# A change to a kernel

A Trainium2 kernel in raw Bass. Each change is traced through the code before it is run; then its result is given, and at the end why.

## The inputs

From the reference program:

~~~python
D_MODEL = 1024
BATCH = 1
SEQ = 512
DEPTH = 2
CHUNK = 64
N_META = 16
N_A_LAYERS = DEPTH // 2
N_B_LAYERS = DEPTH - N_A_LAYERS
D_RNN = 3 * D_MODEL // 2
N_LRU_BLOCKS = 16
LRU_BLOCK = D_RNN // N_LRU_BLOCKS
LRU_C = 8.0
CONV_A_WIDTH = 4
N_FOX_HEADS = 16
FOX_HEAD_DIM = D_MODEL // N_FOX_HEADS
Q_BLOCK = 128
D_FF = ((8 * D_MODEL // 3 + 255) // 256) * 256
CONV_F_WIDTH = 3
DN_ALPHA = (2 * DEPTH) ** 0.25
DN_BETA = (8 * DEPTH) ** -0.25
LN_EPS = 1e-5
SSD_D_INNER = D_MODEL
SSD_HEADDIM = 64
SSD_HEADS = SSD_D_INNER // SSD_HEADDIM
SSD_GROUPS = 2
SSD_STATE = 128
SSD_CONV = 5
SSD_CHUNK = 128
MLSTM_D = D_MODEL
MLSTM_HEADS = 8
MLSTM_HEADDIM = MLSTM_D // MLSTM_HEADS
MLSTM_CHUNK = 128
GLA_HEADS = 4
GLA_DK = D_MODEL // 2
GLA_DV = D_MODEL
GLA_HEAD_DK = GLA_DK // GLA_HEADS
GLA_HEAD_DV = GLA_DV // GLA_HEADS
GLA_RANK = 16
GLA_TAU = 16.0
GLA_CHUNK = 64
FFN_DIM = 11 * D_MODEL // 4
FFN_CONV = 3
NORM_EPS = 1e-6
SSD_XBC = SSD_D_INNER + 2 * SSD_GROUPS * SSD_STATE
def setup_inputs(seed=0):
    out = dict(first_inputs(seed))
    for name, value in second_inputs(seed + 1).items():
        if name != "x":
            out[name + "_2"] = value
    return out
def setup_inputs(seed=0):
    import zlib
    import numpy as np
    out = dict(_drawn_inputs(seed))
    spreads = {}
    factors = {'a_b_r': 25.186, 'a_b_i': 8.0, 'ab_ig_bias_2': 8.0}
    for name, (base, spread) in spreads.items():
        noise = np.random.default_rng([zlib.crc32(name.encode()), seed]).standard_normal(out[name].shape)
        drawn = base * np.exp(spread * noise) if base else spread * noise
        out[name] = jnp.asarray(drawn.astype(out[name].dtype))
    for name, factor in factors.items():
        out[name] = (out[name] * factor).astype(out[name].dtype)
    return out
~~~

## The kernel

This version passes the check below. Parts that the changes do not touch are left out, as marked.

~~~python
from contextlib import ExitStack
import concourse.bass as bass
from concourse import mybir
import numpy as np
F32 = mybir.dt.float32
ALU = mybir.AluOpType
ACT = mybir.ActivationFunctionType
AXX = mybir.AxisListType.X
ds = bass.ds
P = 128
D = 1024
KD = D // P
META = 16
SEQ = 512
T1 = META + SEQ
T2 = SEQ
# ... lines 17 to 20 left out
NF = DFF // P
SLOTS = 4
BUFS = 4
# ... lines 24 to 26 left out
UNITS = {}
# ... lines 28 to 33 left out
N_UNITS = _u
COLS = {}
# ... lines 36 to 61 left out
        self.eng, self.sem, self.n, self.at = eng, sem, 0, 0
# ... lines 63 to 66 left out
    def loop(self, i, per, begin=0):
        self.n -= begin * per
        self.start, self.per, self.begin = self.n, per, begin
        self.at = i * per
    def end(self, trips):
        assert self.n - self.start == self.per, ("per", self.n - self.start)
        self.n += (trips - 1 + self.begin) * self.per
        self.at = 0
def build(nc, x_t, units, cols, gate_w2, out):
    ctx = ExitStack()
    with ctx:
# ... lines 78 to 81 left out
        X = sb("residual", [P, KD, T1])
        Z = sb("stream", [P, KD, T1])
        A = sb("acts", [P, NF, T1])
        W = sb("w_ring", [P, SLOTS, KD, P])
        PAR = sb("params", [P, N_COLS])
        ID = sb("identity", [P, P])
        ONES = sb("ones", [P, P])
        MEANW = sb("mean_weights", [P, 3, P])
# ... lines 90 to 94 left out
        SMALL = sb("small", [P, 192])
        SCR = sb("scratch", [P, 20200])
        PS = ctx.enter_context(nc.psum_tensor("psum", [P, 8, 512], F32))
        PSF = PS[:, :, :].rearrange("p b c -> p (b c)")
        SQ_AT = 0
        def scratch(at, *shape):
            n = int(np.prod(shape))
            v = SCR[:, at:at + n]
            if len(shape) == 2:
                v = v.rearrange("p (a b) -> p a b", a=shape[0])
            if len(shape) == 3:
                v = v.rearrange("p (a b c) -> p a b c", a=shape[0], b=shape[1])
            return v
        def ps_tile(bank, T, rows=P):
# ... lines 109 to 113 left out
        def col(name, k=0, rows=P):
            if isinstance(k, int):
                return PAR[0:rows, COLS[name] + k:COLS[name] + k + 1]
            return PAR[0:rows, ds(k + COLS[name], 1)]
# ... lines 118 to 120 left out
        tile_free = sem("tile_free")
# ... lines 122 to 133 left out
        def S(name):
            if name not in sems:
                sems[name] = sem(name)
            return sems[name]
# ... lines 138 to 166 left out
        def product_done(i, b, p, q, before=0):
# ... lines 168 to 170 left out
        def copy_done(i, b, n, q, before=0):
            return i * 8 + (8 * (b + 1 - before) + 2 * (n - 1) + q + 1)
        def add_done(i, b, what, q, before=0):
# ... lines 174 to 198 left out
        TILES = {}
# ... lines 200 to 220 left out
        def fox_pe(pe, unit, buffer_free, gemm, gemm_tokens, h):
# ... lines 222 to 225 left out
            with pe.Fori(0, KD) as i:
                def tile(j):
                    buffer_free("fox", i, 4, j, 4)
                    s = unit(UNITS["fox"], i, 4, j)
                    if j == 2:
                        chunks = [(1, 0, 0, META)] + [(0, P * q, META + P * q, P) for q in range(4)]
                        gemm_tokens(bank(j), s, h, chunks).then_inc(tile_full, 1)
                    else:
                        gemm(bank(j), [(s, 0, KD)], h, T1).then_inc(tile_full, 1)
# ... lines 235 to 277 left out
                for n, (ch, hh) in enumerate(STEPS):
# ... lines 279 to 283 left out
                    for kb in range(ch + 1):
                        ks, kn = CH[kb]
                        dst = PS[0:kn, 1, 0:qn] if kb == 0 else PS[0:kn, 0, P * (kb - 1):P * (kb - 1) + qn]
# ... lines 287 to 297 left out
        def fox_act(act, c, full):
            full("fox_f", 0, 0, 0)
            nc.scalar.activation(sv(fx_x[0:16, :], T1), ps_tile(2 * (TILES["fox_f"] % 4), T1, 16), ACT.Identity,
                                 bias=col("fox_fb", 0, 16)).then_inc(tile_free, 1)
# ... lines 302 to 306 left out
            with act.Fori(0, KD) as i:
# ... lines 308 to 321 left out
                def scaled(n):
# ... lines 323 to 327 left out
                    nc.scalar.activation(fx_o[0:qn, 64 * hh:64 * hh + 64], PS[0:qn, 2, 64 * hh:64 * hh + 64], ACT.Copy,
                                         scale=fx_rs[0:qn, n % 4:n % 4 + 1]).then_inc(S("fx_on"), 1)
                for n, (ch, hh) in enumerate(STEPS):
# ... lines 331 to 336 left out
                    nc.scalar.activation(fx_p[0:qn, n % 2, 0:ke], PSF[0:qn, base:base + ke], ACT.Exp, bias=fx_nm[0:qn, n % 2:n % 2 + 1],
                                         accum_out=fx_sum[0:qn, n % 2:n % 2 + 1]).then_inc(S("fx_exp"), 1)
# ... lines 339 to 396 left out
        NC4 = T2 // P
# ... lines 398 to 422 left out
        def quarters(ap):
            return ap.rearrange("p (j c) -> p j c", j=NC4)
# ... lines 425 to 447 left out
            def tile(name, t):
                buffer_free(name, 0, 0, t, 2)
                s = unit(UNITS[name], 0, 0, t)
                gemm((TILES[name] + t) % 2, [(s, 0, KD)], h, T2).then_inc(tile_full, 1)
# ... lines 452 to 595 left out
        def ssd_act(act, c, full):
# ... lines 597 to 605 left out
            def silu(q):
                act.wait_ge(S("sd_conv"), q + 1)
                if q < 4:
                    dst = sd_b[:, q, :] if q < 2 else sd_c[:, q - 2, :]
# ... lines 610 to 654 left out
            for hd in range(16):
# ... lines 656 to 658 left out
                for d in range(2):
                    for j in range(NC4):
                        at = T2 * d + P * j
                        fall = a.activation(sd_e[:, hd % 2, at:at + P], PS[:, 2 + 2 * (hd % 2) + d, P * j:P * j + P], ACT.Relu,
                                            bias=mx_cs[:, j, 32 * d + hd:32 * d + hd + 1], scale=-1.0)
# ... lines 664 to 678 left out
        def conv_rest(dve, c, b, w0, signal):
            w = lambda k: PAR[:, w0 + k:w0 + k + 1]
            for k in range(1, 5):
                ins = nc.vector.scalar_tensor_tensor(out=sd_y[:, b, :], in0=sd_xp[:, b, k:k + T2], scalar=w(k), in1=sd_y[:, b, :],
# ... lines 683 to 686 left out
        def ssd_dve(dve, c, log1p_of_exp):
# ... lines 688 to 702 left out
            for d in range(2):
                cols_ = slice(32 * d, 32 * d + 16)
                ins = v.scalar_tensor_tensor(out=la[:, :, cols_], in0=dt_cols[:, :, cols_], scalar=-1.0, in1=over(mx_nega[:, 16 * d:16 * d + 16], 16),
                                             op0=ALU.mult, op1=ALU.mult)
            ins.then_inc(S("mx_la"), 1)
            for q in range(12):
                dve.wait_ge(S("sd_tap"), q + 1)
                conv_rest(dve, c, q % 2, COLS["ab_conv"] + 6 * (8 + q if q < 4 else q - 4), "sd_conv")
                if q == 4:
# ... lines 712 to 714 left out
                    for d in range(2):
                        ins = v.tensor_tensor(g_cols[:, :, 32 * d:32 * d + 8], x[:, :, 32 * d + 24:32 * d + 32], mx_cs[:, :, 32 * d + 16:32 * d + 24],
                                              ALU.subtract)
                    ins.then_inc(S("mx_g"), 1)
                if q == 6:
                    for g in range(2):
                        dve.wait_ge(S("sd_cbp"), g + 1)
                        for d, keep in ((0, LOWER), (1, UPPER)):
                            v.tensor_tensor(quarters(sd_cbm[:, g, d, :]), quarters(PS[:, 2 + g, :]), over(keep[:, :], P), ALU.mult).then_inc(S("sd_cbm"), 1)
# ... lines 724 to 730 left out
            for d in range(2):
                own = slice(32 * d, 32 * d + 8)
                ins = v.tensor_tensor(fl_cols[:, :, own], quarters(PS[:, 5, 0:256])[:, :, own], mx_cs[:, :, 32 * d + 16:32 * d + 24], ALU.add)
            ins.then_inc(S("mx_fm"), 1)
# ... lines 735 to 742 left out
            def state(n):
# ... lines 744 to 754 left out
                v.tensor_tensor(now, now, psum, ALU.add).then_inc(S("sd_h"), 1)
# ... lines 756 to 769 left out
            def with_dt(p):
# ... lines 771 to 775 left out
                for d in range(2):
                    at = 32 * d + 2 * p
                    ins = v.tensor_tensor(four(sd_xdt[p % 2][:, d, :, :]), four(sd_xt[:, :, P * p:P * p + P]),
                                          dt_cols[:, :, at:at + 2].rearrange("p j (h o) -> p j h o", o=1).to_broadcast([P, NC4, 2, 64]), ALU.mult)
                ins.then_inc(S("sd_xdt"), 1)
# ... lines 781 to 784 left out
            def output(p):
# ... lines 786 to 788 left out
                dve.wait_ge(tile_free, BUFS + TILES["ssd"] + 8 + p + 1)
                v.tensor_tensor(y, y, A[:, 8 + p, 0:T2], ALU.mult).then_inc(S("sd_out"), 1)
# ... lines 791 to 799 left out
        def ssd_norm(dve, c):
            v = nc.vector
            for g in range(2):
                dve.wait_ge(S("sd_std"), g + 1)
                c(v.reciprocal(sd_rms[:, g, :], sd_rms[:, g, :]))
                for k in range(4 * g, 4 * g + 4):
                    v.scalar_tensor_tensor(out=A[:, k, 0:T2], in0=A[:, k, 0:T2], scalar=col("ssd_norm", k), in1=sd_rms[:, g, :],
                                           op0=ALU.mult, op1=ALU.mult).then_inc(S("sd_norm"), 1)
        def ssd_pool(pool, c):
            g_ = nc.gpsimd
            c(g_.tensor_tensor(sd_sel[0:48, :], ID[0:48, 0:16], ID[0:48, 32:48], ALU.add))
            g_.tensor_tensor(AFTER, UPPER[:, :], ID[:, :], ALU.subtract)
            g_.tensor_tensor(PRIOR, LOWER[:, :], ID[:, :], ALU.subtract)
            g_.tensor_copy(SD_PICK, sd_sel[0:48, :].rearrange("p (h o) -> p h o", o=1).to_broadcast([48, 16, P])).then_inc(S("sd_consts"), 1)
# ... lines 814 to 817 left out
        def mlstm_tile(pe, unit, buffer_free, gemm, gemm_tokens, h, i, j):
            buffer_free("mlstm", i, 4, j, 2)
            s = unit(UNITS["mlstm"], i, 4, j)
            bank = (TILES["mlstm"] + j) % 2
# ... lines 822 to 825 left out
        def mlstm_pe(pe, unit, buffer_free, gemm, gemm_tokens, h):
            tile = lambda i, j: mlstm_tile(pe, unit, buffer_free, gemm, gemm_tokens, h, i, j)
            def head(i, more):
# ... lines 829 to 835 left out
                pe.wait_ge(tile_free, i * 4 + (BUFS + TILES["mlstm"] + 2))
# ... lines 837 to 848 left out
                pe.wait_ge(tile_free, i * 4 + (BUFS + TILES["mlstm"] + 4))
# ... lines 850 to 861 left out
                for t in range(NC4):
                    mm = nc.tensor.transpose(PS[:, 2, P * t:P * t + P], ml_h[:, t, :], ID[:, :])
                mm.then_inc(S("ml_ot"), 1)
            with pe.Fori(0, 7) as i:
# ... lines 866 to 869 left out
        def mlstm_act(act, c, full):
            a = nc.scalar
            act.wait_ge(S("ml_ones"), 1)
            with act.Fori(0, 8) as i:
                bank = lambda j: (TILES["mlstm"] + j) % 2
                full("mlstm", i, 4, 0)
                a.activation(ml_q, PS[:, bank(0), :], ACT.Copy).then_inc(tile_free, 1)
                full("mlstm", i, 4, 1)
                a.activation(ml_k, PS[:, bank(1), :], ACT.Copy, scale=float(P) ** -0.5).then_inc(tile_free, 1)
                for q in range(8):
# ... lines 880 to 882 left out
                    a.activation(ml_d[:, d, j, lo:hi], ml_d[:, d, j, lo:hi], ACT.Exp).then_inc(S("ml_exp"), 1)
                full("mlstm", i, 4, 2)
                a.activation(ml_v[:, :, 0:P], PS[:, bank(2), :].rearrange("p (j c) -> p j c", j=4), ACT.Copy).then_inc(tile_free, 1)
                full("mlstm", i, 4, 3)
                a.activation(ml_o, PS[:, bank(3), :].rearrange("p (j c) -> p j c", j=4), ACT.Sigmoid).then_inc(tile_free, 1)
                for t in range(NC4):
                    act.wait_ge(S("ml_h"), i * 4 + (t + 1))
                    a.activation(ml_sq, ml_h[:, t, :], ACT.Square, accum_out=ml_ss[:, t:t + 1]).then_inc(S("ml_sum"), 1)
                    act.wait_ge(S("ml_sum"), i * 4 + (t + 1))
                a.activation(ml_ss, ml_ss, ACT.Sqrt, bias=SMALL[:, 181:182], scale=1.0 / P).then_inc(S("ml_std"), 1)
                act.wait_ge(S("ml_ot"), i + 1)
                a.activation(A[:, i + 8, 0:T2], PS[:, 2, :], ACT.Copy, scale=col("mlstm_norm", i)).then_inc(S("ml_out"), 1)
        def mlstm_dve(dve, c):
            v = nc.vector
            v.memset(ml_v[:, :, P:P + 1], 1.0).then_inc(S("ml_ones"), 1)
            def head(i, first):
                for q in range(8):
# ... lines 900 to 903 left out
                    v.tensor_scalar(ml_d[:, d, j, lo:hi], PS[:, 2 + d, lo:hi], g_cols[:, j, ds(i + 32 * d, 1)], 0.0,
                                    ALU.add, ALU.min).then_inc(S("ml_arg"), 1)
# ... lines 906 to 913 left out
                for t in range(NC4):
# ... lines 915 to 918 left out
                    for d in range(2):
                        c(v.scalar_tensor_tensor(out=ml_ad[:, d:d + 1], in0=ml_nd[:, d:d + 1], scalar=fl_cols[:, t, ds(i + 32 * d, 1)],
                                                 in1=den[d], op0=ALU.max, op1=ALU.max))
                    c(v.reciprocal(ml_ad, ml_ad))
                    c(v.tensor_scalar(ml_h[:, t, :], PS[:, bank, 0:P], ml_ad[:, 0:1], None, ALU.mult))
                    c(v.scalar_tensor_tensor(out=ml_h[:, t, :], in0=PS[:, bank, 256:256 + P], scalar=ml_ad[:, 1:2], in1=ml_h[:, t, :],
                                             op0=ALU.mult, op1=ALU.add))
                    v.tensor_tensor(ml_h[:, t, :], ml_h[:, t, :], ml_o[:, t, :], ALU.mult).then_inc(S("ml_h"), 1)
                dve.wait_ge(S("ml_std"), i + 1)
                c(v.reciprocal(ml_ss, ml_ss))
                for t in range(NC4):
                    ins = v.tensor_scalar(ml_h[:, t, :], ml_h[:, t, :], ml_ss[:, t:t + 1], None, ALU.mult)
                    if t < NC4 - 1:
                        c(ins)
                ins.then_inc(S("ml_hn"), 1)
            head(0, True)
            with dve.Fori(1, 8) as i:
                c.loop(i, 4 * (1 + 2 + 1 + 2) + 1 + 3, begin=1)
                head(i, False)
            c.end(7)
        def mlstm_pool(pool, c):
            pool.wait_ge(S("sd_out"), 8)
            with pool.Fori(0, 8) as i:
                pool.wait_ge(S("ml_bcast"), i + 1)
                nc.gpsimd.tensor_tensor(ml_m[0:40, :], ML_NEG_M[0:40, :], sd_sel[0:40, ds(i, 1)].to_broadcast([40, T2]), ALU.mult).then_inc(S("ml_rm"), 1)
                for q in range(8):
                    j, d = divmod(q, 2)
                    pool.wait_ge(S("ml_exp"), i * 8 + (q + 1))
                    own = ml_d[:, d, j, P * j:P * j + P]
                    nc.gpsimd.tensor_tensor(own, own, (LOWER, UPPER)[d][:, :], ALU.mult).then_inc(S("ml_mask"), 1)
# ... lines 949 to 959 stand in the diff
        GSTEPS = [[(0, q, q + 1) for q in range(NG - 1)], [(1, q, q - 1) for q in range(NG - 1, 0, -1)]]
        GSTEPS = [s for pair in zip(*GSTEPS) for s in pair]
        NST = len(GSTEPS)
        def gl_rows(ch):
            return slice(GC * (ch % 2), GC * (ch % 2) + GC)
        def gla_pe(pe, unit, buffer_free, gemm, gemm_tokens, h):
            pe.wait_ge(tile_free, BUFS + TILES["gla_pre"])
            s = unit(UNITS["gla_pre"], 0, 0, 0)
            gemm(TILES["gla_pre"] % 2, [(s, 0, KD)], h, T2, 0, 48, ready=lambda k: when("glain", "x", k + 1)).then_inc(tile_full, 1)
            def tile(t):
# ... lines 970 to 989 stand in the diff
                    for j in range(NC4):
                        mm = nc.tensor.transpose(PS[:, 4 + d, P * j:P * j + P], gl_ke[:, d, P * j:P * j + P], ID[:, :])
                    mm.then_inc(S("gl_kp"), 1)
                for d in range(2):
                    for ch in range(NG):
# ... lines 995 to 1075 stand in the diff
            for d, at in ((0, 0), (1, GC - 1)):
                c(v.memset(gl_reset[:, d, :].rearrange("p (a b) -> p a b", b=GC)[:, :, at:at + 1], 0.0))
            for d, keep in ((0, LOWER), (1, UPPER)):
# ... lines 1079 to 1129 stand in the diff
            for q in range(4):
                sp.dma_start(X[:, 2 * q:2 * q + 2, :], x_t[:, 2 * q:2 * q + 2, :]).then_inc(x_loaded[q], 16)
            sp.dma_start(PAR[:, :], cols).then_inc(loaded, 16)
            for b in range(1, SLOTS):
                sp.dma_start(W[:, b, :, :], units[b]).then_inc(w_full[b], 16)
            sp.dma_start(gl_w2[:, :], gate_w2).then_inc(w2_loaded, 16)
            for n in range(SLOTS, N_UNITS):
                sp.wait_ge(*slot_left(n - SLOTS))
                sp.dma_start(W[:, n % SLOTS, :, :], units[n]).then_inc(w_full[n % SLOTS], 16)
            sp.wait_ge(*when("ffn3", "x", KD))
            sp.dma_start(out, X[:, :, META:T1]).then_inc(out_done, 16)
            sp.wait_ge(out_done, 16)
        @block.tensor
        def _(pe):
            def unit(base, i, per, j):
                u = base + j
                slot = u % SLOTS
                if isinstance(i, int):
                    pe.wait_ge(w_full[slot], 16 * ((u + i * per) // SLOTS + 1))
                else:
                    pe.wait_ge(w_full[slot], i * (16 * (per // SLOTS)) + 16 * (u // SLOTS + 1))
                return slot
            def buffer_free(name, i, per, j, bufs):
                pe.wait_ge(tile_free, i * per + (TILES[name] + j + 1 + BUFS - bufs))
            def gemm(bank, slots, rhs, T, m0=0, m1=P, last=True, ready=None):
                for slot, first, count in slots:
# ... lines 1156 to 1166 left out
            def gemm_tokens(bank, slot, h, chunks):
                for b, c, t, rows in chunks:
                    for k in range(KD):
                        mm = nc.tensor.matmul(PS[0:rows, bank + b, c:c + P], h(k)[:, t:t + rows], W[:, slot, k, :],
                                              start=(k == 0), stop=(k == KD - 1))
                        if k == 0 and (b, c, t, rows) == chunks[-1]:
# ... lines 1173 to 1180 left out
            def quads(i, b, u0, h, T, chunk, src, ready=None):
                H = T // 2
                for p, q in PRODUCTS:
# ... lines 1184 to 1216 left out
                    for k in range(h):
                        if ready and q == 0 and p in (1, 2):
                            pe.wait_ge(*ready(k + (h if p == 2 else 0)))
                        mm = nc.tensor.matmul(out, weights(k), moving(k), start=(p in (1, 2, 5) and k == 0), stop=(k == h - 1),
                                              skip_group_check=(p != 2))
                    mm.then_inc(q_product, 1)
            def down(name, u0, b, chunk, T):
                for c, count in enumerate(KS[name]):
                    with pe.Fori(0, 2) as i:
                        quads(i, b + 2 * c, u0 + KD * c, count // 2, T, chunk + c, lambda k, t, e, c=c: A[:, KD * c + k, t:e])
            def projection(name, T):
                pe.wait_ge(tile_free, BUFS + TILES[name])
                down(name, UNITS[name], BODIES[name], CHUNKS[name], T)
            def norm(name, T, centred, summed=False):
                if centred:
                    pe.wait_ge(tile_free, BUFS + {"lru": TILES["ffn0"], "ffn0": TILES["fox_f"], "fox": TILES["ffn1"], "ffn1": TILES["ssd_pre"]}[name])
                    pe.wait_ge(*when(name, "zsum", KD - 1))
                    for b, t, n in parts(T):
                        mm = nc.tensor.matmul(PS[:, b, 0:n], MEANW[:, 0, :], NORM_MU[:, t:t + n], start=True, stop=True)
                    mm.then_inc(shared("mean", name), 1)
                if summed:
                    pe.wait_ge(tile_free, BUFS + {"mix": TILES["ffn2"], "ffn2": TILES["gla_pre"], "gla": TILES["ffn3"], "ffn3": TILES["end"]}[name])
                    pe.wait_ge(*when(name, "sqsum", KD - 1))
                    nc.tensor.matmul(PS[:, 2, 0:T], MEANW[:, 0, :], NORM_MU[:, 0:T], start=True, stop=True).then_inc(shared("var", name), 1)
                    return
                for k in range(KD):
                    pe.wait_ge(*when(name, "sq", k + 1))
                    for b, t, n in parts(T):
                        mm = nc.tensor.matmul(PS[:, 2 + b, 0:n], MEANW[:, 0, :], A[:, k, t:t + n], start=(k == 0), stop=(k == KD - 1))
                mm.then_inc(shared("var", name), 1)
            def ffn(n, T, h, before):
                name = f"ffn{n}"
                normed = lambda k: when(before, "x", k + 1)
                pe.wait_ge(tile_free, BUFS + TILES[name])
                with pe.Fori(0, NF // 2) as i:
# ... lines 1252 to 1257 left out
            with pe.Fori(0, 4) as i:
# ... lines 1259 to 1310 left out
        def _(act):
            c = Chain(act, s_act)
            credit(act, "ml_out")
            act.sem_inc(tile_free, BUFS)
            act.sem_inc(q_copied, 8)
            def full(name, i, per, j):
                act.wait_ge(tile_full, i * per + (TILES[name] + j + 1))
            def copies(i, b, T):
                H = T // 2
                for n, p, what in ((1, 1, "11"), (2, 6, "12"), (3, 7, "22")):
                    for q in range(2):
                        act.wait_ge(q_product, product_done(i, b, p, q))
                        act.wait_ge(q_added, add_done(i, b, what, q, before=1))
                        nc.scalar.activation(kept(q, n, H), quad_bank(q, p, H), ACT.Copy).then_inc(q_copied, 1)
            def down(name, b, T):
                H = T // 2
                for c in range(len(KS[name])):
                    with act.Fori(0, 2) as i:
                        copies(i, b + 2 * c, T)
                        for q in range(2):
                            act.wait_ge(q_product, product_done(i, b + 2 * c, 4, q))
                            act.wait_ge(q_added, add_done(i, b + 2 * c, "12", q, before=1))
                            nc.scalar.activation(kept(q, 4, H), quad_bank(q, 4, H), ACT.Copy).then_inc(q_copied, 1)
# ... lines 1334 to 1336 left out
            def squares(name, T):
                if T == T2:
                    norm_of = {"mix_out": "mix", "gla_out": "gla"}.get(name, name)
                    for k in range(KD):
                        act.wait_ge(q_added, z_ready(norm_of, k))
                        nc.scalar.activation(scratch(SQ_AT, KD, T2)[:, k, :], Z[:, k, 0:T2], ACT.Square).then_inc(shared("sq", norm_of), 1)
            def norm(name, T, src, centred, ready, ready_n, eps):
                if centred:
                    act.wait_ge(*when(name, "mean", 1))
                    nc.scalar.activation(sv(NORM_MU[:, 0:T], T), ps_tile(0, T), ACT.Copy).then_inc(shared("mu", name), 1)
                spare = 96 + NORMS.index(name)
                nc.scalar.activation(SMALL[:, spare:spare + 1], SMALL[:, eps:eps + 1], ACT.Sqrt)
                for k in range(KD if ready else 0):
                    act.wait_ge(ready, ready_n(k))
                    nc.scalar.activation(A[:, k, 0:T], src(k), ACT.Square).then_inc(shared("sq", name), 1)
                act.wait_ge(*when(name, "var", 1))
                nc.scalar.activation(sv(NORM_R[:, 0:T], T), ps_tile(2, T), ACT.Sqrt, bias=SMALL[:, eps:eps + 1]).then_inc(shared("std", name), 1)
                if centred:
                    for k in range(KD):
                        act.wait_ge(*when(name, "sc", k + 1))
                        nc.scalar.activation(X[:, k, :], Z[:, k, :], ACT.Identity, bias=bias_col(name, k)).then_inc(shared("x", name), 1)
            def bias_col(name, k):
                return {"lru": col("ln1_b", k), "ffn0": col("ln2_b", k), "fox": col("ln1_b", 8 + k), "ffn1": col("ln2_b", 8 + k)}[name]
            def ffn(n, T):
# ... lines 1361 to 1363 left out
                par = COLS[name]
                nc.scalar.activation(SMALL[:, 110 + n:111 + n], SMALL[:, 182:183], ACT.Gelu_apprx_tanh)
                act.wait_ge(*when(name, "pad", 1))
                with act.Fori(0, NF // 2) as i:
                    copies(i, b, T)
                    def tap(j):
                        w0 = 16 * i + (par + 8 * (j // 2) + 4 * (j % 2))
                        nc.scalar.activation(y[:, j, 0:T], xp[:, j, 0:T], ACT.Identity, bias=PAR[:, ds(w0 + 3, 1)],
                                             scale=PAR[:, ds(w0, 1)]).then_inc(shared("tap", name), 1)
                    act.wait_ge(*when(name, "act", i * 2))
                    for q in range(2):
                        act.wait_ge(q_product, product_done(i, b, 4, q))
                        act.wait_ge(*when(name, "conv", i * 4))
                        nc.scalar.activation(xp[:, 2 * q, off:off + H], quad_bank(q, 4, H), ACT.Copy).then_inc(q_copied, 1)
# ... lines 1378 to 1393 left out
            with act.Fori(0, 4) as i:
                c.loop(i, 3)
                act.wait_ge(S("lru_act"), i * 3 + 1)
                for j in range(3):
# ... lines 1398 to 1401 left out
                    nc.scalar.activation(rc[:, j, :], xp[:, j, 0:T1], ACT.Identity, bias=PAR[:, ds(w0 + 4, 1)],
                                         scale=PAR[:, ds(w0, 1)]).then_inc(S("lru_tap"), 1)
# ... lines 1404 to 1407 left out
                for g, dst, b in ((0, r, "a_br"), (1, ig, "a_bi")):
                    for j in range(3):
                        full("lru", i, 12, 4 + 3 * g + j)
                        nc.scalar.activation(sv(dst[:, j, :], T1), ps_tile(2 * ((4 + 3 * g + j) % 4), T1), ACT.Sigmoid,
                                             bias=col(b, i * 3 + j)).then_inc(tile_free, 1)
# ... lines 1413 to 1449 left out
        def _(dve):
# ... lines 1451 to 1464 left out
            def moving(chunk, n, h, src, H, T):
                first, second = lambda a, z: src(0, h, a, z), lambda a, z: src(h, 2 * h, a, z)
                t = lambda m: combo(chunk, m, h)[:, :, 0:H]
                if n == 1:
                    if chunk >= 2:
                        dve.wait_ge(q_product, product_done(0, CHUNK_LAST[chunk - 2], 3, 1))
                    ins = v.tensor_tensor(t(1), first(H, T), first(0, H), ALU.subtract)
                if n == 2:
                    dve.wait_ge(q_moving, moving_ready(chunk, 1))
                    ins = v.tensor_tensor(t(2), second(H, T), t(1), ALU.subtract)
                if n == 3:
                    ins = v.tensor_tensor(t(3), second(H, T), first(H, T), ALU.subtract)
                if n == 4:
                    dve.wait_ge(q_moving, moving_ready(chunk, 2))
                    ins = v.tensor_tensor(t(4), second(0, H), t(2), ALU.subtract)
# ... lines 1480 to 1482 left out
            def down(name, T):
                H, chunk = T // 2, CHUNKS[name] + (name in FFNS)
                b = BODIES[name] + (NF // 2 if name in FFNS else 0)
                for part in range(len(KS[name])):
# ... lines 1487 to 1490 left out
                    with dve.Fori(0, 2) as i:
# ... lines 1492 to 1495 left out
                        for what, p, n in (("22", 5, 3), ("11", 2, 1), ("21", 4, 4), ("12", 3, 2)):
                            for q in range(2):
                                m, t = 2 * q + (what[0] == "2"), H * (what[1] == "2")
                                z, x, add = Z[:, i * 4 + m, t:t + H], X[:, i * 4 + m, t:t + H], kept(q, n, H)
# ... lines 1500 to 1555 left out
            def ffn(n, T, before):
# ... lines 1557 to 1559 left out
                par = COLS[name]
# ... lines 1561 to 1744 left out
    at = [0]
# ... lines 1746 to 1796 left out
        for w, c0, n, into in ((ab, dt0 + 16 * d, 16, 32 * d), (ab, gates0 + 16 + 8 * d, 8, 32 * d + 16), (ab, gates0 + 8 * d, 8, 32 * d + 24)):
# ... lines 1798 to 1875 left out
~~~

## The check

Each version is built for the chip and then run in the instruction-level simulator with its race detector on. The run must end, and the outputs must be finite and agree with the reference within bounds. A version can fail by a data race, a semaphore race, a deadlock, NaN or inf, wrong values, a read of memory that it has not written, or a refusal by the build. The simulator fills memory that was never written with NaN and refuses most reads of bytes that still belong to an earlier tile.

## Change 1, to the kernel above

~~~diff
--- before.py
+++ after.py
@@ -949,11 +949,11 @@
         GC = 64
         NG = T2 // GC
         GLA_HEADS = 4
-        gl_q, gl_k, gl_v, gl_sr = scratch(0, T2), scratch(512, T2), scratch(1024, NC4, 256), scratch(2048, 2, T2)
+        gl_q, gl_k, gl_v, gl_sr = scratch(0, T2), scratch(512, T2), scratch(1024, NC4, 256), scratch(2048, NC4, 256)
         gl_x, gl_ab, gl_bc = scratch(3072, 2, T2), scratch(4096, 2, T2), scratch(5120, 2, T2)
         gl_qi, gl_ki, gl_ke = scratch(6144, 2, T2), scratch(7168, 2, T2), scratch(8192, 2, T2)
         gl_kt, gl_dec, gl_st = scratch(9216, 2, NC4, P), scratch(10240, 2, NG), scratch(10256, 2, NG, 256)
-        gl_att, gl_o, gl_sq, gl_rn = scratch(14352, 2, NC4, GC), scratch(14864, 2, T2), scratch(15888, 2, T2), scratch(16912, T2)
+        gl_att, gl_y, gl_sq, gl_ss = scratch(14352, 2, NC4, GC), scratch(14864, NC4, 256), scratch(15888, NC4, 256), scratch(16912, NC4)
         gl_reset, gl_lr, gl_ws = scratch(17424, 2, T2), scratch(18448, T2), scratch(19472, P)
         gl_w2 = sb("gate_w2_sb", [48, T2])
         gl_mask = scratch(19600, 2, GC)
@@ -970,20 +970,34 @@
                 buffer_free("gla", 0, 0, t, 2)
                 s = unit(UNITS["gla"], 0, 0, t)
                 bank = (TILES["gla"] + t) % 2
-                if t % 6 in (2, 3):
+                if t % 6 >= 2:
                     gemm_tokens(bank, s, h, [(0, P * q, P * q, P) for q in range(NC4)]).then_inc(tile_full, 1)
                 else:
                     gemm(bank, [(s, 0, KD)], h, T2).then_inc(tile_full, 1)
-            tile(0)
-            tile(1)
-            for n in range(GLA_HEADS):
-                pe.wait_ge(S("gl_out"), 2 * n + 1)
+            def logits(n):
                 pe.wait_ge(S("gl_ws"), n + 1)
+                if n > 0:
+                    pe.wait_ge(S("gl_st"), NST * n)
                 apart(pe)
                 for d in range(2):
                     mm = nc.tensor.matmul(PS[:, 2 + d, :], gl_ws[32 * d:32 * d + 16, :], gl_lr[32 * d:32 * d + 16, :], start=True, stop=True)
                 mm.then_inc(S("gl_lg"), 1)
-                for j in range(2, 6):
+            def turn_y(n):
+                pe.wait_ge(S("gl_y"), n + 1)
+                pe.wait_ge(S("gl_lx"), min(2 * n + 4, 2 * GLA_HEADS))
+                for a in range(2):
+                    for j in range(NC4):
+                        mm = nc.tensor.transpose(PS[:, 2 + a, P * j:P * j + P], gl_y[:, j, P * a:P * a + P], ID[:, :])
+                    mm.then_inc(S("gl_yt"), 1)
+            tile(0)
+            tile(1)
+            for n in range(GLA_HEADS):
+                pe.wait_ge(S("gl_zero"), 1)
+                logits(n)
+                tile(6 * n + 2)
+                if n > 0:
+                    turn_y(n - 1)
+                for j in range(3, 6):
                     tile(6 * n + j)
                 pe.wait_ge(S("gl_in"), 2 * n + 2)
                 for d in range(2):
@@ -995,81 +1009,81 @@
                         mm = nc.tensor.matmul(PS[gl_rows(ch), 6 + d, GC * (ch // 2):GC * (ch // 2) + GC], gl_ki[:, d, GC * ch:GC * ch + GC],
                                               gl_qi[:, d, GC * ch:GC * ch + GC], start=True, stop=True)
                     mm.then_inc(S("gl_att"), 1)
-                pe.wait_ge(S("gl_kt"), 2 * n + 2)
-                pe.wait_ge(tile_free, BUFS + TILES["gla"] + 6 * n + 6)
-                for q, (d, ch, to) in enumerate(GSTEPS):
-                    if q >= 2:
-                        pe.wait_ge(S("gl_st"), NST * n + q - 1)
-                    nc.tensor.matmul(PS[:, 2 + q % 2, 0:256], gl_kt[gl_rows(ch), d, ch // 2, :], gl_v[gl_rows(ch), ch // 2, :],
-                                     start=True, stop=True).then_inc(S("gl_u"), 1)
                 if n + 1 < GLA_HEADS:
                     tile(6 * n + 6)
-                pe.wait_ge(S("gl_am"), 2 * n + 2)
-                pe.wait_ge(S("gl_st"), NST * (n + 1))
-                for a in range(2):
-                    for par in range(2):
-                        for ch in range(par, NG, 2):
-                            dst = PS[:, (4, 7)[par] + a * (1, -1)[par], GC * (ch // 2):GC * (ch // 2) + GC]
-                            ds_ = [d for d in range(2) if (ch > 0 if d == 0 else ch < NG - 1)]
-                            for d in range(2):
-                                nc.tensor.matmul(dst, gl_v[gl_rows(ch), ch // 2, P * a:P * a + P], gl_att[gl_rows(ch), d, ch // 2, :],
-                                                 start=(d == 0), stop=False)
-                            for d in ds_:
-                                mm = nc.tensor.matmul(dst, gl_st[:, d, ch, P * a:P * a + P], gl_qi[:, d, GC * ch:GC * ch + GC],
-                                                      start=False, stop=(d == ds_[-1]))
-                    mm.then_inc(S("gl_o"), 1)
-                for a in range(2):
-                    pe.wait_ge(S("gl_sq"), 2 * n + a + 1)
-                    mm = nc.tensor.matmul(PS[:, 2, :], MEANW[:, 2, :], gl_sq[:, a, :], start=(a == 0), stop=(a == 1))
-                mm.then_inc(S("gl_ms"), 1)
+                pe.wait_ge(S("gl_kt"), 2 * n + 2)
+                pe.wait_ge(S("gl_out"), 2 * n + 1)
+                pe.wait_ge(tile_free, BUFS + TILES["gla"] + 6 * n + 4)
+                for q, (d, ch, to) in enumerate(GSTEPS):
+                    if q >= 4:
+                        pe.wait_ge(S("gl_st"), NST * n + q - 3)
+                    nc.tensor.matmul(PS[:, 2 + q // 2 % 2, 256 * (q % 2):256 * (q % 2) + 256], gl_kt[gl_rows(ch), d, ch // 2, :],
+                                     gl_v[gl_rows(ch), ch // 2, :], start=True, stop=True).then_inc(S("gl_u"), 1)
                 if n + 1 < GLA_HEADS:
                     tile(6 * n + 7)
+                pe.wait_ge(S("gl_am"), n + 1)
+                for ch in range(NG):
+                    nc.tensor.matmul(PS[gl_rows(ch), 4 + ch // 2, 0:256], gl_att[gl_rows(ch), 0, ch // 2, :], gl_v[gl_rows(ch), ch // 2, :],
+                                     start=True, stop=False)
+                pe.wait_ge(S("gl_st"), NST * (n + 1))
+                for ch in range(NG):
+                    into = [d for d in range(2) if (ch > 0 if d == 0 else ch < NG - 1)]
+                    for d in into:
+                        mm = nc.tensor.matmul(PS[gl_rows(ch), 4 + ch // 2, 0:256], gl_qi[:, d, GC * ch:GC * ch + GC], gl_st[:, d, ch, :],
+                                              start=False, stop=(d == into[-1]), skip_group_check=True)
+                    if ch % 2 == 1:
+                        mm.then_inc(S("gl_o"), 1)
+            turn_y(GLA_HEADS - 1)
             pe.wait_ge(S("gl_out"), 8 + 1)
         def gla_act(act, c, full):
             a_ = nc.scalar
             full("gla_pre", 0, 0, 0)
             act.wait_ge(S("gl_zero"), 1)
             a_.activation(gl_lr[0:48, :], PS[0:48, TILES["gla_pre"] % 2, :], ACT.Copy).then_inc(tile_free, 1)
-            with act.Fori(0, 2) as i:
-                c.loop(i, 4)
-                for b in range(2):
-                    bank = lambda j: (TILES["gla"] + j) % 2
-                    act.wait_ge(S("gl_out"), i * 4 + 2 * b + 1)
-                    full("gla", i, 12, 6 * b)
-                    a_.activation(gl_q, PS[:, bank(0), :], ACT.Copy, scale=float(P) ** -0.5).then_inc(tile_free, 1)
-                    full("gla", i, 12, 6 * b + 1)
-                    a_.activation(gl_k, PS[:, bank(1), :], ACT.Copy).then_inc(tile_free, 1)
-                    act.wait_ge(S("gl_lg"), i * 2 + (b + 1))
-                    for d in range(2):
-                        a_.activation(gl_x[:, d, :], PS[:, 2 + d, :], ACT.Identity, bias=col("gate_b", i * 2 + (b + 4 * d))).then_inc(S("gl_lx"), 1)
-                    for d in range(2):
-                        act.wait_ge(S("gl_abs"), i * 4 + (2 * b + d + 1))
-                        c(a_.activation(gl_ab[:, d, :], gl_ab[:, d, :], ACT.Exp, scale=-1.0))
-                        a_.activation(gl_ab[:, d, :], gl_ab[:, d, :], ACT.Ln, bias=SMALL[:, 182:183]).then_inc(S("gl_ln"), 1)
-                    for a in range(2):
-                        full("gla", i, 12, 6 * b + 2 + a)
-                        a_.activation(gl_v[:, :, P * a:P * a + P], PS[:, bank(2 + a), :].rearrange("p (j c) -> p j c", j=4), ACT.Copy).then_inc(tile_free, 1)
-                    for d in range(2):
-                        act.wait_ge(S("gl_cum"), i * 4 + (2 * b + d + 1))
-                        a_.activation(gl_qi[:, d, :], gl_bc[:, d, :], ACT.Exp, scale=1.0 / 16)
-                        a_.activation(gl_ki[:, d, :], gl_bc[:, d, :], ACT.Exp, scale=-1.0 / 16).then_inc(S("gl_exp"), 1)
-                    for a in range(2):
-                        full("gla", i, 12, 6 * b + 4 + a)
-                        a_.activation(gl_sr[:, a, :], PS[:, bank(4 + a), :], ACT.Silu).then_inc(tile_free, 1)
-                    for d in range(2):
-                        act.wait_ge(S("gl_kp"), i * 4 + (2 * b + d + 1))
-                        a_.activation(gl_kt[:, d, :, :], PS[:, 4 + d, :].rearrange("p (j c) -> p j c", j=4), ACT.Copy).then_inc(S("gl_kt"), 1)
-                    for a in range(2):
-                        act.wait_ge(S("gl_o"), i * 4 + (2 * b + a + 1))
-                        for par in range(2):
-                            o = a_.activation(gl_o[:, a, :].rearrange("p (j r c) -> p r j c", j=4, r=2)[:, par],
-                                              PS[:, (4, 7)[par] + a * (1, -1)[par], 0:256].rearrange("p (j c) -> p j c", j=4), ACT.Copy)
-                        o.then_inc(S("gl_oc"), 1)
-                        act.wait_ge(S("gl_oc"), i * 4 + (2 * b + a + 1))
-                        a_.activation(gl_sq[:, a, :], gl_o[:, a, :], ACT.Square).then_inc(S("gl_sq"), 1)
-                    act.wait_ge(S("gl_ms"), i * 2 + (b + 1))
-                    a_.activation(gl_rn, PS[:, 2, :], ACT.Sqrt, bias=SMALL[:, 181:182]).then_inc(S("gl_std"), 1)
-            c.end(2)
+            bank = lambda j: (TILES["gla"] + j) % 2
+            def query_key(n):
+                full("gla", 0, 0, 6 * n)
+                a_.activation(gl_q, PS[:, bank(0), :], ACT.Copy, scale=float(P) ** -0.5).then_inc(tile_free, 1)
+                full("gla", 0, 0, 6 * n + 1)
+                a_.activation(gl_k, PS[:, bank(1), :], ACT.Copy).then_inc(tile_free, 1)
+            def finish(n):
+                for a in range(2):
+                    act.wait_ge(S("gl_yt"), 2 * n + a + 1)
+                    a_.activation(A[:, 2 * n + a, 0:T2], PS[:, 2 + a, :], ACT.Copy, scale=col("gla_norm", 2 * n + a)).then_inc(S("gl_out"), 1)
+            query_key(0)
+            for n in range(GLA_HEADS):
+                act.wait_ge(S("gl_lg"), n + 1)
+                for d in range(2):
+                    a_.activation(gl_x[:, d, :], PS[:, 2 + d, :], ACT.Identity, bias=col("gate_b", n + 4 * d)).then_inc(S("gl_lx"), 1)
+                for d in range(2):
+                    act.wait_ge(S("gl_abs"), 2 * n + d + 1)
+                    a_.activation(gl_ab[:, d, :], gl_ab[:, d, :], ACT.Exp, scale=-1.0).then_inc(S("gl_ex"), 1)
+                for d in range(2):
+                    act.wait_ge(S("gl_ex"), 2 * n + d + 1)
+                    a_.activation(gl_ab[:, d, :], gl_ab[:, d, :], ACT.Ln, bias=SMALL[:, 182:183]).then_inc(S("gl_ln"), 1)
+                for a in range(2):
+                    full("gla", 0, 0, 6 * n + 2 + a)
+                    a_.activation(gl_v[:, :, P * a:P * a + P], quarters(PS[:, bank(2 + a), :]), ACT.Copy).then_inc(tile_free, 1)
+                    if a == 0 and n > 0:
+                        finish(n - 1)
+                for d in range(2):
+                    act.wait_ge(S("gl_cum"), 2 * n + d + 1)
+                    a_.activation(gl_qi[:, d, :], gl_bc[:, d, :], ACT.Exp, scale=1.0 / 16)
+                    a_.activation(gl_ki[:, d, :], gl_bc[:, d, :], ACT.Exp, scale=-1.0 / 16).then_inc(S("gl_exp"), 1)
+                for a in range(2):
+                    full("gla", 0, 0, 6 * n + 4 + a)
+                    a_.activation(gl_sr[:, :, P * a:P * a + P], quarters(PS[:, bank(4 + a), :]), ACT.Silu).then_inc(tile_free, 1)
+                for d in range(2):
+                    act.wait_ge(S("gl_kp"), 2 * n + d + 1)
+                    a_.activation(gl_kt[:, d, :, :], quarters(PS[:, 4 + d, :]), ACT.Copy).then_inc(S("gl_kt"), 1)
+                if n + 1 < GLA_HEADS:
+                    query_key(n + 1)
+                for j in range(NC4):
+                    act.wait_ge(S("gl_o"), NC4 * n + j + 1)
+                    a_.activation(gl_sq[:, j, :], PS[:, 4 + j, 0:256], ACT.Square, accum_out=gl_ss[:, j:j + 1]).then_inc(S("gl_sq"), 1)
+                act.wait_ge(S("gl_sq"), NC4 * (n + 1))
+                a_.activation(gl_ss, gl_ss, ACT.Sqrt, bias=SMALL[:, 181:182], scale=1.0 / 256).then_inc(S("gl_std"), 1)
+            finish(GLA_HEADS - 1)
         def gla_dve(dve, c):
             v = nc.vector
             c(v.memset(gl_reset[:, :, :], 1.0))
@@ -1079,51 +1093,51 @@
                 for par in range(2):
                     r = slice(GC * par, GC * par + GC)
                     c(v.tensor_copy(gl_mask[r, d, :], keep[r, r]))
-            v.memset(gl_rn, 0.0).then_inc(S("gl_zero"), 1)
+            v.memset(gl_y[:, :, :], 0.0).then_inc(S("gl_zero"), 1)
             dve.wait_ge(w2_loaded, 16)
-            with dve.Fori(0, 2) as i:
-                c.loop(i, 2 * (2 * 1 + 2 * 3 + 1 + 2))
-                for b in range(2):
-                    v.tensor_copy(gl_ws[0:48, :], gl_w2[0:48, ds(i * 256 + P * b, P)]).then_inc(S("gl_ws"), 1)
-                    for d in range(2):
-                        dve.wait_ge(S("gl_lx"), i * 4 + (2 * b + d + 1))
-                        v.scalar_tensor_tensor(out=gl_ab[:, d, :], in0=gl_x[:, d, :], scalar=-1.0, in1=gl_x[:, d, :], op0=ALU.mult,
-                                               op1=ALU.max).then_inc(S("gl_abs"), 1)
-                    for d in range(2):
-                        dve.wait_ge(S("gl_ln"), i * 4 + (2 * b + d + 1))
-                        c(v.scalar_tensor_tensor(out=gl_x[:, d, :], in0=gl_x[:, d, :], scalar=0.0, in1=gl_ab[:, d, :], op0=ALU.min, op1=ALU.subtract))
-                        rev = (1, -1)[d]
-                        v.tensor_tensor_scan(gl_bc[:, d, ::rev], gl_reset[:, d, ::rev], gl_x[:, d, ::rev], 0.0, ALU.mult, ALU.add).then_inc(S("gl_cum"), 1)
-                    for d in range(2):
-                        dve.wait_ge(S("gl_exp"), i * 4 + (2 * b + d + 1))
-                        end = (GC - 1, 0)[d]
-                        chunks = lambda ap: ap.rearrange("p (a b) -> p a b", b=GC)
-                        c(v.tensor_copy(gl_dec[:, d, :], chunks(gl_qi[:, d, :])[:, :, end]))
-                        c(v.tensor_tensor(gl_qi[:, d, :], gl_qi[:, d, :], gl_q, ALU.mult))
-                        c(v.tensor_tensor(gl_ki[:, d, :], gl_ki[:, d, :], gl_k, ALU.mult))
-                        v.tensor_tensor(chunks(gl_ke[:, d, :]), chunks(gl_ki[:, d, :]), gl_dec[:, d, :].rearrange("p (a b) -> p a b", b=1).to_broadcast([P, NG, GC]),
-                                        ALU.mult).then_inc(S("gl_in"), 1)
-                    for d in range(2):
-                        dve.wait_ge(S("gl_att"), i * 4 + (2 * b + d + 1))
-                        v.tensor_tensor(gl_att[:, d, :, :], PS[:, 6 + d, 0:256].rearrange("p (a b) -> p a b", b=GC),
-                                        gl_mask[:, d, :].rearrange("p (a b) -> p a b", a=1).to_broadcast([P, NC4, GC]), ALU.mult).then_inc(S("gl_am"), 1)
-                    for q, (d, ch, to) in enumerate(GSTEPS):
-                        dve.wait_ge(S("gl_u"), i * (2 * NST) + (NST * b + q + 1))
-                        u = PS[:, 2 + q % 2, 0:256]
-                        if q < 2:
-                            ins = v.tensor_copy(gl_st[:, d, to, :], u)
-                        else:
-                            dve.wait_ge(S("gl_st"), i * (2 * NST) + (NST * b + q - 1))
-                            ins = v.scalar_tensor_tensor(out=gl_st[:, d, to, :], in0=gl_st[:, d, ch, :], scalar=gl_dec[:, d, ch:ch + 1], in1=u,
-                                                         op0=ALU.mult, op1=ALU.add)
-                        ins.then_inc(S("gl_st"), 1)
-                    dve.wait_ge(S("gl_std"), i * 2 + (b + 1))
-                    c(v.reciprocal(gl_rn, gl_rn))
-                    for a in range(2):
-                        k = i * 4 + (2 * b + a)
-                        c(v.scalar_tensor_tensor(out=gl_o[:, a, :], in0=gl_o[:, a, :], scalar=col("gla_norm", k), in1=gl_rn, op0=ALU.mult, op1=ALU.mult))
-                        v.tensor_tensor(A[:, k, 0:T2], gl_o[:, a, :], gl_sr[:, a, :], ALU.mult).then_inc(S("gl_out"), 1)
-            c.end(2)
+            chunks = lambda ap: ap.rearrange("p (a b) -> p a b", b=GC)
+            v.tensor_copy(gl_ws[0:48, :], gl_w2[0:48, 0:P]).then_inc(S("gl_ws"), 1)
+            for n in range(GLA_HEADS):
+                for d in range(2):
+                    dve.wait_ge(S("gl_lx"), 2 * n + d + 1)
+                    v.scalar_tensor_tensor(out=gl_ab[:, d, :], in0=gl_x[:, d, :], scalar=-1.0, in1=gl_x[:, d, :], op0=ALU.mult,
+                                           op1=ALU.max).then_inc(S("gl_abs"), 1)
+                if n + 1 < GLA_HEADS:
+                    v.tensor_copy(gl_ws[0:48, :], gl_w2[0:48, P * (n + 1):P * (n + 2)]).then_inc(S("gl_ws"), 1)
+                for d in range(2):
+                    dve.wait_ge(S("gl_ln"), 2 * n + d + 1)
+                    c(v.scalar_tensor_tensor(out=gl_x[:, d, :], in0=gl_x[:, d, :], scalar=0.0, in1=gl_ab[:, d, :], op0=ALU.min, op1=ALU.subtract))
+                    rev = (1, -1)[d]
+                    v.tensor_tensor_scan(gl_bc[:, d, ::rev], gl_reset[:, d, ::rev], gl_x[:, d, ::rev], 0.0, ALU.mult, ALU.add).then_inc(S("gl_cum"), 1)
+                for d in range(2):
+                    dve.wait_ge(S("gl_exp"), 2 * n + d + 1)
+                    end = (GC - 1, 0)[d]
+                    c(v.tensor_copy(gl_dec[:, d, :], chunks(gl_qi[:, d, :])[:, :, end]))
+                    v.tensor_tensor(gl_qi[:, d, :], gl_qi[:, d, :], gl_q, ALU.mult)
+                    c(v.tensor_tensor(gl_ki[:, d, :], gl_ki[:, d, :], gl_k, ALU.mult))
+                    v.tensor_tensor(chunks(gl_ke[:, d, :]), chunks(gl_ki[:, d, :]), gl_dec[:, d, :].rearrange("p (a b) -> p a b", b=1).to_broadcast([P, NG, GC]),
+                                    ALU.mult).then_inc(S("gl_in"), 1)
+                for d in range(2):
+                    dve.wait_ge(S("gl_att"), 2 * n + d + 1)
+                    c(v.tensor_tensor(gl_att[:, d, :, :], PS[:, 6 + d, 0:256].rearrange("p (a b) -> p a b", b=GC),
+                                      gl_mask[:, d, :].rearrange("p (a b) -> p a b", a=1).to_broadcast([P, NC4, GC]), ALU.mult))
+                v.tensor_tensor(gl_att[:, 0, :, :], gl_att[:, 0, :, :], gl_att[:, 1, :, :], ALU.add).then_inc(S("gl_am"), 1)
+                for q, (d, ch, to) in enumerate(GSTEPS):
+                    dve.wait_ge(S("gl_u"), NST * n + q + 1)
+                    u = PS[:, 2 + q // 2 % 2, 256 * (q % 2):256 * (q % 2) + 256]
+                    if q < 2:
+                        ins = v.tensor_copy(gl_st[:, d, to, :], u)
+                    else:
+                        dve.wait_ge(S("gl_st"), NST * n + q - 1)
+                        ins = v.scalar_tensor_tensor(out=gl_st[:, d, to, :], in0=gl_st[:, d, ch, :], scalar=gl_dec[:, d, ch:ch + 1], in1=u,
+                                                     op0=ALU.mult, op1=ALU.add)
+                    ins.then_inc(S("gl_st"), 1)
+                dve.wait_ge(S("gl_std"), n + 1)
+                c(v.reciprocal(gl_ss, gl_ss))
+                for j in range(NC4):
+                    ins = v.scalar_tensor_tensor(out=gl_y[:, j, :], in0=PS[:, 4 + j, 0:256], scalar=gl_ss[:, j:j + 1], in1=gl_sr[:, j, :],
+                                                 op0=ALU.mult, op1=ALU.mult)
+                ins.then_inc(S("gl_y"), 1)
         @block.sync
         def _(sp):
             sp.dma_start(W[:, 0, :, :], units[0]).then_inc(w_full[0], 16)
~~~

### Trace

1. Hunks in order.
 - Scratch: `gl_sr` becomes `[NC4, 256]`. `gl_o` becomes `gl_y`, `gl_sq` becomes `[NC4, 256]`, and `gl_rn` (512) becomes `gl_ss` (4 columns).
 - PE: tiles 4 and 5 of a head go through `gemm_tokens`. `logits` and `turn_y` are new (banks 2, 3; `gl_y`, `gl_yt`, `gl_lx`). The state matmuls use half banks of 2 and 3, and the outputs go token-major into banks 4 to 7. `gl_ms` and its matmuls are gone.
 - ACT: the loop is unrolled, with `query_key`, `finish` (now writes A and increments `gl_out`), `gl_ex`, and Square with `accum_out`. `gl_oc` is gone.
 - DVE: unrolled; `gl_ws` is copied one head early; `gl_att` is summed over d with one `gl_am` per head; the state reads half banks; `gl_y` comes from banks 4 to 7.

2. Scratch. `gl_sr` spans 2048 to 3072 as before. `gl_y` spans 14864 to 15888, `gl_sq` 15888 to 16912, `gl_ss` 16912 to 16916. `gl_reset` starts at 17424. Nothing overlaps and nothing grows.

3. Output layout. `matmul(PS[gl_rows(ch), 4 + ch // 2, 0:256], gl_att[gl_rows(ch), 0, ch // 2, :], gl_v[...])` has K = 64 keys, M = 64 queries, N = 256. The state term has lhsT `gl_qi` [128, 64] and rhs `gl_st` [128, 256]. Shapes agree. The RMS divides a sum over 256 values by 256. `gla_norm` is per channel, and is applied after the transpose as a per-partition scale. The arithmetic matches the old form.

4. Do the `start=True` clears hurt the open groups? In bank 4, ch 0 writes partitions 0:64 and ch 1 writes 64:128. The Trainium skill's PSUM page limits a clear to the bank and the quadrants written, so ch 1 leaves ch 0's bits alone. Later matmuls use `start=False` over set bits and add. No partial sum is lost. The check's view of two open groups in one bank is not printed.

5. `gl_ws`, head 0 to 1. DVE overwrites it after `gl_lx` 2, which follows `gl_lg` 1, so `logits(0)` has read it. `logits(1)` waits `gl_ws` 2 and `gl_st` 14 (NST = 14), so banks 2 and 3 have been drained by then.

6. `turn_y(0)` runs in head 1. It waits `gl_y` 1 and `gl_lx` 4, the latter meaning ACT has read both logits banks of head 1. The state matmuls of head 1 wait `gl_out` 3, after both `finish(0)` reads if one initial credit exists. The old waits already needed that credit (8 increments against a wait of 9); its line is left out. For the last head, min gives 8 and ACT gives exactly 8.

7. Could the engines wait on each other? Head 1 on ACT: `gl_lx` 3, 4, then Exp and Ln, tile 8, then `finish(0)` waiting `gl_yt`. PE issues tile 8 before `turn_y(0)`, and DVE made `gl_y` 1 from `gl_std` 1, already given in head 0. Tile 9 follows. In head 0, tile 6 needs tile 4 released by Silu, and tile 7 needs tile 5. Neither needs a later PE instruction. `query_key(1)` needs tiles 6 and 7, both issued before the output matmuls. There is no cycle.

8. Overwrites between heads. `query_key(n+1)` writes `gl_q` and `gl_k` after `gl_kp` 2n+2, which follows `gl_in` 2n+2, so DVE has finished with them. ACT writes `gl_v` and `gl_qi` after all four `gl_o`. ACT rewrites `gl_sr` after `gl_cum` of the next head, which DVE gives after its `gl_y` instructions. Next-head transposes into banks 4 and 5 wait `gl_in`, also after those reads. These are ordered.

9. Removing `c` from the `gl_qi` product: the next instruction touches `gl_ki` and `gl_k`, disjoint from it, and the chained product and `gl_ke` follow before `gl_in`. Nothing dependent lies between.

10. State banks. The new line is `PS[:, 2 + q // 2 % 2, 256 * (q % 2):256 * (q % 2) + 256]`, and GSTEPS begins (0,0,1), (1,7,6), (0,1,2), (1,6,5).
 - q = 0: ch 0, bank 2, columns 0:256
 - q = 1: ch 7, bank 2, columns 256:512
 - q = 2: ch 1, bank 3, columns 0:256
 - q = 3: ch 6, bank 3, columns 256:512
 - q = 4: bank 2, columns 0:256 again
 The PE wait is only `if q >= 4: pe.wait_ge(S("gl_st"), NST * n + q - 3)`. Before, q = 0 and q = 1 were in banks 2 and 3, and q = 2 waited for the copy of q = 0.

11. Is DVE's read of q = 0 apart from PE's write of q = 1? DVE waits `gl_u >= NST * n + q + 1`, at n = 0 the value 1, given when q = 0 completes. It then runs `tensor_copy` from bank 2, columns 0:256. The q = 1 matmul into bank 2, columns 256:512, all partitions, has no wait and is the next PE instruction. Nothing orders the two. The PSUM page reports a collision for a TensorE write with a VectorE read in one bank and quadrant, even at disjoint columns, with wrong data read.

12. Does the reuse close it? At q = 4 PE waits `gl_st` 1, meaning only q = 0 has been drained. DVE may then be reading q = 1 from bank 2, columns 256:512, while PE writes columns 0:256 of that bank. At q = 8 the wait is 5, while q = 5 (bank 2, upper half) needs 6. At q = 12 it is 9, while q = 9 needs 10. Each reuse leaves the other half unguarded, in every head.

13. PE against PE. q = 0 has K on partitions 0:64 (`gl_rows(0)`) and q = 1 has K on partitions 64:128 (`gl_rows(7)`). Both write all 128 partitions of bank 2, back to back with no wait. These are different row tiles into one bank and quadrant, which the same page reports as a collision too. The old banks, apart by q parity, kept them separate.

14. Other bank sharing: ACT's Square reads bank 4+j after `gl_o` j+1 while PE writes bank 5+j onward. DVE reads banks 4 to 7 after `gl_std`, when ACT is done with them. Attention masks read bank 6 while PE may still write 7. All are different banks. The first output matmuls alternate row tiles in bank 4 but in different quadrants.

15. Weighing. Data layout, semaphore counts and buffer reuse close. The half-bank state ring does not: a read of one half of bank 2 or 3 is unordered with a matmul into the other half, and neighbouring row tiles share a bank. By address the halves are disjoint, so a checker looking only at bytes would let it through; a bank-level checker stops at the first state steps of head 0. The forecast is a PSUM bank conflict.

Verdict before the run: it fails with a data race (chance of passing: 36 in 100).

### Result

The version failed with a data race.

~~~text
PsumBankConflict: PSUM bank conflict (core 0): PE WRITE(psum) and the earlier PE WRITE(psum) both use PSUM bank 2, partitions 0-31, and nothing orders them: the earlier instruction is PE instruction #6878 and engine PE is only synchronized with PE instructions through #6853. PSUM collision: two Tensor Engine matmuls from different row tiles (stationary operands at SBUF partitions 0 and 64, tiling mode 64x128) write the same PSUM bank quadrant (partitions 0-127 and 0-127) without ordering. The PE array runs different row tiles of one tiling mode concurrently; on trn2 this is NRT error 1004 (PSUM_COLLISION) at 4 or more fp32 columns per matmul and silently wrong sums at 1-2 columns.
Prior Instruction I-5419 :  PE Matmult wait:S[tile_free]>=143 out=[dt.float32@psum_set+1024:[[4096, 128], [1, 256]]] in=[dt.float32@scratch_set+1024:[[20200, 64], [1, 256]], dt.float32@scratch_set+9216:[[20200, 64], [1, 128]]] start_tensor_calc=True stop_tensor_calc=True tile_size=(64, 128) tile_position=(0, 0)  update:S[gl_u]++1
Current Instruction I-5420 :  PE Matmult out=[dt.float32@psum_set+1280:[[4096, 128], [1, 256]]] in=[dt.float32@scratch_set+1294592:[[20200, 64], [1, 256]], dt.float32@scratch_set+1302912:[[20200, 64], [1, 128]]] start_tensor_calc=True stop_tensor_calc=True tile_size=(64, 128) tile_position=(64, 0)  update:S[gl_u]++1
~~~

## Why change 1 failed

Another version passed the same check. Against the failing version:

~~~diff
--- before.py
+++ after.py
@@ -1017,20 +1017,20 @@
                 for q, (d, ch, to) in enumerate(GSTEPS):
                     if q >= 4:
                         pe.wait_ge(S("gl_st"), NST * n + q - 3)
-                    nc.tensor.matmul(PS[:, 2 + q // 2 % 2, 256 * (q % 2):256 * (q % 2) + 256], gl_kt[gl_rows(ch), d, ch // 2, :],
+                    nc.tensor.matmul(PS[:, 2 + q % 4, 0:256], gl_kt[gl_rows(ch), d, ch // 2, :],
                                      gl_v[gl_rows(ch), ch // 2, :], start=True, stop=True).then_inc(S("gl_u"), 1)
                 if n + 1 < GLA_HEADS:
                     tile(6 * n + 7)
                 pe.wait_ge(S("gl_am"), n + 1)
+                pe.wait_ge(S("gl_st"), NST * (n + 1))
                 for ch in range(NG):
                     nc.tensor.matmul(PS[gl_rows(ch), 4 + ch // 2, 0:256], gl_att[gl_rows(ch), 0, ch // 2, :], gl_v[gl_rows(ch), ch // 2, :],
-                                     start=True, stop=False)
-                pe.wait_ge(S("gl_st"), NST * (n + 1))
+                                     start=True, stop=True)
                 for ch in range(NG):
                     into = [d for d in range(2) if (ch > 0 if d == 0 else ch < NG - 1)]
                     for d in into:
                         mm = nc.tensor.matmul(PS[gl_rows(ch), 4 + ch // 2, 0:256], gl_qi[:, d, GC * ch:GC * ch + GC], gl_st[:, d, ch, :],
-                                              start=False, stop=(d == into[-1]), skip_group_check=True)
+                                              start=False, stop=True, skip_group_check=True)
                     if ch % 2 == 1:
                         mm.then_inc(S("gl_o"), 1)
             turn_y(GLA_HEADS - 1)
@@ -1124,7 +1124,7 @@
                 v.tensor_tensor(gl_att[:, 0, :, :], gl_att[:, 0, :, :], gl_att[:, 1, :, :], ALU.add).then_inc(S("gl_am"), 1)
                 for q, (d, ch, to) in enumerate(GSTEPS):
                     dve.wait_ge(S("gl_u"), NST * n + q + 1)
-                    u = PS[:, 2 + q // 2 % 2, 256 * (q % 2):256 * (q % 2) + 256]
+                    u = PS[:, 2 + q % 4, 0:256]
                     if q < 2:
                         ins = v.tensor_copy(gl_st[:, d, to, :], u)
                     else:
~~~

The new destination `PS[:, 2 + q // 2 % 2, 256 * (q % 2):256 * (q % 2) + 256]` puts q = 0 and q = 1 both in bank 2. GSTEPS begins (0,0,1), (1,7,6), so `gl_rows(0)` gives K on partitions 0:64 and `gl_rows(7)` gives 64:128. These are two row tiles, and both write all 128 partitions. The only wait is under `if q >= 4`, so nothing orders q = 1 after q = 0. The message names this pair: I-5419 at psum offset 1024 (bank 2, column 0) with tile_position (0, 0), and I-5420 at 1280 (column 256) with (64, 0). In the old code `2 + q % 2` put these two in different banks.

The repair's `PS[:, 2 + q % 4, 0:256]`, on PE and on DVE, gives each of four steps its own bank. The wait for `gl_st` at q - 3 then covers that bank's own last read, so it is a cure, and it also parts PE's writes from DVE's reads. Banks 4 and 5 now serve the state ring too, so moving `pe.wait_ge(S("gl_st"), NST * (n + 1))` ahead of the attention matmuls is needed to protect them.

The rule is in the message and the PSUM page: different row tiles may not write one bank and quadrant at once. At 256 columns a chip would raise error 1004.

The trace in hindsight. The forecast was right. Step 13 decided it, naming the reported pair, the row tiles and the bank. The PE-write against DVE-read conflict of steps 11 and 12 is supported by the code and the PSUM page but no run shows it; the passing version does not have it. The result settles that the checker works by bank and quadrant, the doubt left in step 15. Step 4's doubt about open groups in one bank is settled only for the passing version, where every group closes with `stop=True`; the failing form was not run that far. Step 6 rested on a left-out line for the `gl_out` credit.

To carry over. When matmul outputs are repacked so that two share a PSUM bank, check for each pair that shares it the SBUF start partition of the operands and the wait between them. Different row tiles of one tiling mode that write the same quadrant need separate banks or an ordering, even at disjoint columns.
